# A change to a kernel

A Trainium2 kernel in raw Bass. Each change is traced through the code before it is run; then its result is given, and at the end why.

## The inputs

From the reference program:

~~~python
D_MODEL = 1024
BATCH = 1
SEQ = 128
DEPTH = 2
DEC_BATCH = 1
DEC_SEQ = 128
PAST_LEN = 128
GRID_W = 64
N_EVEN = (DEPTH + 1) // 2
N_ODD = DEPTH // 2
H_A = 8
DK_A = 64
DV_A = 64
CHUNK = 16
H_B = 8
Q_RANK = 256
KV_RANK = 128
D_NOPE = 64
D_ROPE = 32
DV_B = 64
ROPE_BASE = 10000.0
Q_BLOCK = 128
H_C = 16
N_C = 64
W_LORA = 64
A_LORA = 64
G_LORA = 128
D_FF = 2816
N_EXPERTS = 8
TOP_K = 2
D_FF_EXPERT = 2816
EPS = 1e-6
GN_EPS = 64e-5
HGRN_SIZES = (H_A * DK_A, H_A * DK_A, H_A * DK_A, H_A * DV_A, H_A * DV_A)
MLA_SIZES = (Q_RANK, KV_RANK, D_ROPE)
P_EVEN = sum(HGRN_SIZES) + sum(MLA_SIZES)
MIX_EVEN = H_A * DV_A + H_B * DV_B
kernel_name = 'hybrid_hgrn2_mla_rwkv7_prefix_dit'
~~~

The reference program's inputs, by name, type and shape:

~~~text
x_prompt: float32 [1, 128, 1024]
x_sample: float32 [1, 128, 1024]
cache_ckv: float32 [1, 1, 128, 128]
cache_krope: float32 [1, 1, 128, 32]
state_hgrn: float32 [1, 1, 2, 8, 64, 64]
state_rwkv: float32 [1, 1, 2, 16, 64, 64]
c: float32 [1, 1024]
c_ctx: float32 [1024]
ada_w: float32 [2, 1024, 6144]
ada_b: float32 [2, 6144]
norm_gains: float32 [2, 4, 1024]
ev_w_in: float32 [1, 1024, 2976]
hgrn_lb_logits: float32 [1, 2, 512]
hgrn_norm: float32 [1, 64]
mla_q_norm: float32 [1, 256]
mla_w_q_up: float32 [1, 256, 768]
mla_kv_norm: float32 [1, 128]
mla_w_kv_up: float32 [1, 128, 1024]
ev_w_out: float32 [1, 1024, 1024]
rw_mu: float32 [1, 6, 1024]
rw_w_r: float32 [1, 1024, 1024]
rw_w_k: float32 [1, 1024, 1024]
rw_w_v: float32 [1, 1024, 1024]
rw_w_o: float32 [1, 1024, 1024]
rw_w0: float32 [1, 2, 1024]
rw_w1: float32 [1, 2, 1024, 64]
rw_w2: float32 [1, 2, 64, 1024]
rw_a0: float32 [1, 1024]
rw_a1: float32 [1, 1024, 64]
rw_a2: float32 [1, 64, 1024]
rw_g1: float32 [1, 1024, 128]
rw_g2: float32 [1, 128, 1024]
rw_k_k: float32 [1, 1024]
rw_k_a: float32 [1, 1024]
rw_r_k: float32 [1, 1024]
rw_ln_w: float32 [1, 1024]
rw_ln_b: float32 [1, 1024]
ffn_w_gate: float32 [1, 1024, 2816]
ffn_w_up: float32 [1, 1024, 2816]
ffn_w_down: float32 [1, 2816, 1024]
moe_router: float32 [1, 1024, 8]
moe_w_gate: float32 [1, 8, 1024, 2816]
moe_w_up: float32 [1, 8, 1024, 2816]
moe_w_down: float32 [1, 8, 2816, 1024]
~~~

## The kernel

This version passes the check below. Parts that the changes do not touch are left out, as marked.

~~~python
import math
from contextlib import ExitStack, contextmanager
import concourse.bass as bass
import numpy as np
from concourse import mybir
F32 = mybir.dt.float32
I32 = mybir.dt.int32
U8 = mybir.dt.uint8
ALU = mybir.AluOpType
ACT = mybir.ActivationFunctionType
AX = mybir.AxisListType
P = 128
D = 1024
KC = D // P
NST = 2
TW = 256
WARM_TAIL, WARM_HEAD = 1, 6
RING = 11
FT = 2816 // TW
NE = 8
CAP = 86
UNITS = NE + 5
HB = 22
ROWS, LOOPS = 4, 5
UT = 3 * HB
# ... lines 26 to 34 left out
ADA_TILES = 4
# ... lines 36 to 41 left out
N_FFN = N_ADA1 + 3 * ADA_TILES
N_ADA2 = N_FFN + 3 * FT
N_ODD = N_ADA2 + 3 * ADA_TILES
N_V = N_ODD + 12
N_G2 = N_V + 4
N_ODD_OUT = N_G2 + 1
N_ADA3 = N_ODD_OUT + 4
N_MOE = N_ADA3 + ADA_TILES + 1
ADA_ORDER = (0, 1, 2, 3, 4, 6, 7, 5, 8, 9, 10, 11)
ADA_FIRST = ([0, ADA_TILES] + [N_ADA + ADA_TILES * n for n in range(-1, 2)] + [N_ADA1 + ADA_TILES * n for n in range(3)] +
# ... lines 52 to 64 stand in the diff
    return ADA_FIRST[n] + ADA_TILES
def gate_taken(t):
    return 2 * t + 1 if t < 2 else 3 * t
def up_taken(t):
# ... lines 69 to 89 stand in the diff
NPV = 274
C_ID, C_TRI, C_BLK, C_COS, C_SIN, C_ONE, C_STRIP = 0, 128, 640, 768, 800, 832, 833
C_TOK = C_STRIP + NE
C_BASE = C_TOK + NST
NCST = C_BASE + 2
def constants():
    c = np.zeros((P, NCST), np.float32)
    i = np.arange(P)
    row, col = i[:, None], i[None, :]
    c[:, C_ID:C_ID + P] = row == col
    c[:, C_ONE] = 1
    c[:, C_STRIP:C_STRIP + NE] = row % 32 == np.arange(NE)[None, :]
    c[:, C_TOK:C_TOK + NST] = row + P * np.arange(NST)[None, :]
    c[:, C_BASE:C_BASE + 2] = (2 * NST * P + row) * np.array([[1, -1]])
# ... lines 104 to 106 left out
        at = C_TRI + P + a * 3 * DH
# ... lines 108 to 112 left out
    inv = (1.0 / (np.float32(10000.0) ** (np.arange(8, dtype=np.float32) / 8))).astype(np.float32)
    ar = (i // GRID_W).astype(np.float32)[:, None] * inv
    ac = (i % GRID_W).astype(np.float32)[:, None] * inv
    ang = np.concatenate([ar, ar, ac, ac], 1)
    sign = np.tile(np.repeat(np.array([-1.0, 1.0], np.float32), 8), 2)
    c[:, C_COS:C_COS + 32] = np.cos(ang)
    c[:, C_SIN:C_SIN + 32] = np.sin(ang) * sign
    m = np.zeros((P, MASKS, P), np.float32)
# ... lines 121 to 123 left out
        m[:, 2 * l + 1] = same & ((row >> l) % 2 == 1) & ((col >> l) % 2 == 0)
    return c, m.reshape(P, -1)
def program(nc, t, out):
    ctx = ExitStack()
    with ctx:
        def sb(name, shape, dt=F32):
            return ctx.enter_context(nc.sbuf_tensor(name, shape, dt))
        sems = {}
        def sem(name):
            if name not in sems:
# ... lines 134 to 139 stand in the diff
        GB = sb("gb", [P, NST, D])
        W = [sb(f"w{i}", [P, 2048]) for i in range(10)]
        CST = sb("cst", [P, NCST])
        MSK = sb("msk", [P, MASKS * P], U8)
        PV = sb("pv", [P, NPV])
        SHIFTS = [sb(f"mod{l}", [P, 2, KC, NST]) for l in range(2)]
        AGS = [sb(f"ag{l}", [P, 4, KC, NST]) for l in range(2)]
        CT = sb("ct", [P, KC * NST + 30])
        SM = sb("sm", [P, 200])
        banks = ctx.enter_context(nc.psum_tensor("banks", [P, 4096], F32))
# ... lines 150 to 153 left out
        before = CST[:, C_TRI:C_TRI + P]
        def sided(x, level, side):
            w = 1 << level
            if len(x.shape) == 3:
# ... lines 158 to 169 left out
        AT = [W[7], W[8]]
# ... lines 171 to 207 left out
        SGM = [fm(W[4]), fm(W[5])]
# ... lines 209 to 219 left out
        spare = lambda k: ring[:, FREE[k], :]
# ... lines 221 to 224 left out
        BD = [b[:, 1024:1536].rearrange("p (d s n) -> p d s n", d=2, s=2) for b in DECAYED]
        KDC = [b[:, 1536:2048].rearrange("p (d s n) -> p d s n", d=2, s=2) for b in DECAYED]
# ... lines 227 to 238 left out
        EE = W[7][:, 516:1032].rearrange("p (a n) -> p a n", a=4)
# ... lines 240 to 248 left out
        def four(lo):
            return banks[:, lo * 512:(lo + 2) * 512].rearrange("p (g n) -> p g n", g=4)
# ... lines 251 to 262 left out
        XS_MADE = {name: n + 2 for n, name in enumerate("kwagrv")}
# ... lines 264 to 269 left out
        HID = [W[j // 4][:, (j % 4) * 512:(j % 4 + 1) * 512] for j in range(FT)]
        HID_SUMS = [W[3 + j // 4][:, (j % 4) * 512:(j % 4 + 1) * 512] for j in range(FT)]
# ... lines 272 to 284 left out
        TBL = sb("tbl", [P, 16], I32)
# ... lines 286 to 311 left out
        def shifted_by(u, prev, k, c):
            return u * k + c if prev is None or c >= 0 else prev * k + (k + c)
        class Counts:
# ... lines 315 to 319 left out
            def so_far(self, name):
                if self.i is None:
# ... lines 322 to 337 left out
        class Walk:
            def __init__(self):
                self.n, self.due = 0, [0] * RING
            def next(self, loads=1):
                s = slot_of(self.n)
                self.n += 1
                self.due[s] += 16 * loads
                return s, self.due[s]
        block = ctx.enter_context(nc.Block())
        @block.sync
        def _(sp):
            walk = Walk()
            def tile(parts):
                n = walk.n
                s, _ = walk.next(len(parts))
                if n >= RING:
                    sp.wait_ge(sem("tile_used"), tile_before(n) + 1)
                for dst, src in parts:
                    sp.dma_start(dst(ring[:, s, :]), src).then_inc(sem(f"slot{s}"), 16)
            def laid(src, n=KC * TW):
                return (lambda slot: slot[:, 0:n], src[:, 0:n])
            def whole(a, n, src, parts=P):
                return (lambda slot: slot[0:parts, a:a + n], src)
# ... lines 361 to 365 left out
            def hidden(wg, wu, wd):
                for j in range(FT):
                    tile([laid(wg[j])])
                    tile([laid(wu[j])])
                for j in range(FT):
# ... lines 371 to 398 left out
            tile([whole(0, 1024, t["rw_a2"][0], 64)])
            for n in range(2, 4):
                tile([laid(t["rw_w_r"][n])])
            for n in range(4):
                tile([laid(t["rw_w_v"][n])])
            tile([whole(0, 1024, t["rw_g2"][0])])
            for n in range(4):
                tile([laid(t["rw_w_o"][n])])
            ada_group(11)
# ... lines 408 to 427 stand in the diff
            sp.wait_ge(sem("table"), 1)
            with sp.Fori(NE - 1, sp.value_load(TBL[0:1, UNITS:UNITS + 1], min_val=NE, max_val=UNITS)) as u:
                expert_tiles(u, sp.value_load(TBL[0:1, bass.ds(u, 1)], min_val=0, max_val=NE - 1))
            for n in range(4):
                h, st = divmod(n, 2)
                sp.wait_ge(sem("x"), 6 + n + 1)
                sp.dma_start(out[("y_prompt", "y_sample")[st]][0][:, h * 512:(h + 1) * 512],
                             X[:, st, h * 512:(h + 1) * 512]).then_inc(sem("stored_y"), 16)
            sp.wait_ge(sem("stored_y"), 64)
        @block.gpsimd
        def _(pool):
# ... lines 439 to 441 left out
            def load(dst, src, ev):
                pool.dma_start(dst, src).then_inc(sem(ev), 16)
# ... lines 444 to 461 left out
            for d in range(2):
                pool.wait_ge(sem("heads_copied"), 4 + d + 1)
                for h in range(2):
                    dst = out["new_hgrn"][0, 0, d].rearrange("(c h) k v -> h k c v", h=2)[h]
                    pool.dma_start(dst, SH[64 * h:64 * h + 64, d, :, 64 * h:64 * h + 64]).then_inc(sem("stored_hgrn"), 16)
# ... lines 467 to 471 left out
            pool.wait_ge(sem("tile_used"), N_V - RING + 1)
# ... lines 473 to 475 left out
            def stored_states(i):
                pool.wait_ge(sem("so"), i + 1)
                for d, hp in enumerate(HALVES):
                    dst = out["new_rwkv"][0, 0, d].rearrange("(c h) v k -> c v h k", h=2)[i]
                    pool.dma_start(dst, SO[hp, :].rearrange("v (h k) -> v h k", h=2)).then_inc(sem("stored_rwkv"), 16)
            stored_states(0)
            for ln, dst in (("rw_ln_w", LN_GAIN), ("rw_ln_b", LN_BIAS)):
                for h in range(2):
                    load(dst[h], t[ln][0][h * 512:(h + 1) * 512].partition_broadcast(P), "ln_in")
# ... lines 485 to 493 left out
            last = pool.value_load(TBL[0:1, UNITS + 1:UNITS + 2], min_val=NE - 1, max_val=UNITS - 1)
            with pool.Fori(1, units) as u:
# ... lines 496 to 498 left out
                pool.indirect_dma_start(SUMS[:, :], bass.IndirectOffsetOnAxis(ap=SLOT_ROW[0:CAP, 0:1], axis=0),
                                        YG[0:CAP, :], None).then_inc(sem("rows_written"), 16)
            pool.wait_ge(sem("rows_written"), rows_written(last))
# ... lines 502 to 506 left out
        def _(pe):
            mm, tr = nc.tensor.matmul, nc.tensor.transpose
            walk = Walk()
            def arrived(loads=1, i=None, per=0):
                s, due = walk.next(loads)
                pe.wait_ge(sem(f"slot{s}"), due if i is None else i * per + due)
                return ring[:, s, :]
# ... lines 514 to 520 left out
            def products(src, w, feature_major, n=TW):
                b = target()
                for a in range(2):
                    for k in range(KC):
                        if feature_major:
                            ins = mm(b[:, a * TW:(a + 1) * TW], w[:, k, a * P:(a + 1) * P], src[:, k, :],
                                     start=k == 0, stop=k == KC - 1)
                        else:
                            ins = mm(b[:, a * TW:a * TW + n], src[:, k, a * P:(a + 1) * P], w[:, k, 0:n],
                                     start=k == 0, stop=k == KC - 1)
                ins.then_inc(sem("tile_used"), 1)
            def tile_product(src, feature_major, n=TW):
                w = arrived()[:, 0:KC * n].rearrange("p (k n) -> p k n", k=KC)
                products(src, w, feature_major, n)
            def free_slot():
                pe.drain().then_inc(sem("tile_used"), 1)
# ... lines 537 to 539 left out
            def ada_tile(n, j):
                if n == 4 and j == 0:
                    pe.wait_ge(sem("ada_sums"), n)
                w = arrived()[:, :].rearrange("p (k n) -> p k n", k=2)
# ... lines 544 to 547 left out
                ins.then_inc(sem("tile_used"), 1)
# ... lines 549 to 575 left out
            def turn(src, k, base=0, ready=None):
                for h in range(2):
                    if ready:
                        pe.wait_ge(sem(ready), h + 1)
                    for st in range(NST):
                        for c in range(4):
                            ins = tr(bank[base + 2 * st + h][:, c * P:(c + 1) * P], src(4 * h + c, st), ident)
# ... lines 583 to 585 left out
            pe.sem_inc(sem("tile_used0"), N_MOE)
# ... lines 587 to 598 left out
            def half(p, a):
                n = TW if EVEN_ORDER[p] < 11 else 160
                if a == 0:
                    held["w"] = arrived()[:, 0:KC * n].rearrange("p (k n) -> p k n", k=KC)
# ... lines 603 to 615 left out
                if a:
                    ins.then_inc(sem("tile_used"), 1)
                    proj[0] = p + 1
            taken = [0]
# ... lines 620 to 626 left out
            def level(lv, d, pair):
                n = taken[0]
                taken[0] += 1
# ... lines 630 to 634 left out
                    pe.wait_ge(sem("at"), n - 1)
                for j in range(4):
                    seg = ((4 * d + 2 * pair) * 2 + j) * P
                    for tile in level_tiles(lv, d, n):
                        for h, hp in enumerate(HALVES):
# ... lines 640 to 643 left out
                            if j == 3 and tile is level_tiles(lv, d, n)[-1]:
# ... lines 645 to 661 left out
            for p in range(2):
                half(p, 0)
                half(p, 1)
            half(2, 0)
            level(0, 0, 0)
            half(2, 1)
            level(1, 0, 0)
            for n in range(6):
                half(3 + n // 2, n % 2)
                level(2 + n, 0, 0)
                level(n, 1, 0)
            half(6, 0)
            level(6, 1, 0)
            level(0, 0, 1)
            half(6, 1)
# ... lines 677 to 679 left out
            for n in range(6):
                half(7 + n // 2, n % 2)
                level(2 + n, 0, 1)
                level(1 + n, 1, 1)
            half(10, 0)
            level(7, 1, 1)
            half(10, 1)
            pe.wait_ge(sem("at"), 8 * 4)
            pe.wait_ge(sem("proj_copied"), 10)
            outputs_a(0)
            half(11, 0)
# ... lines 691 to 699 left out
            half(11, 1)
# ... lines 701 to 707 left out
            for n, src in enumerate((CC, CKN[:, 1, :], CKN[:, 0, :])):
                ins = tr(bank[7][:, n * P:(n + 1) * P], src, ident)
# ... lines 710 to 723 left out
            w = arrived()[:, 0:1536].rearrange("p (k n) -> p k n", k=2)
            pe.wait_ge(sem("latents_copied"), 1)
            pe.wait_ge(sem("heads_copied"), 6)
            for st in range(NST):
                for half in range(2):
                    b = bank[(1, 2, 3, 6)[2 * st + half]]
                    for k in range(2):
                        ins = mm(b[:, 0:384], CQT[:, k, st * P:(st + 1) * P], w[:, k, half * 384:(half + 1) * 384],
# ... lines 732 to 735 left out
            w = arrived()[:, 0:1024].rearrange("p (h m n) -> p h m n", h=HA, m=2)
# ... lines 737 to 815 left out
            def hidden():
                def gate_up(j):
                    tiles = [arrived()[:, :].rearrange("p (k n) -> p k n", k=KC) for _ in range(2)]
                    def block(a, half):
                        return lambda which, k: tiles[which][:, 4 * half + k, a * P:(a + 1) * P]
                    def summed(n):
                        return lambda which, k: weight_sums(2 * j + which, n)[:, k * P:(k + 1) * P]
                    def x(half, st):
                        return lambda k: HT[:, 4 * half + k, st * P:(st + 1) * P]
                    def x_sum(n):
                        return lambda k: X_SUMS[:, n, k * P:(k + 1) * P]
                    def product(r, lhs, rhs, first, done):
                        for which in range(2):
                            for k in range(4):
                                ins = mm(region(j, r)[:, which * P:(which + 1) * P], lhs(which, k), rhs(k),
                                         start=first and which == 0 and k == 0, stop=k == 3, skip_group_check=True)
                            if which or done == "tile_used":
                                ins.then_inc(sem(done), 1)
                    if j >= 2:
                        pe.wait_ge(sem("hid"), j - 1)
                    if j == 0:
                        pe.wait_ge(sem("ht0"), KC + 4)
                    product(0, block(0, 0), x(0, 0), True, "seven")
                    pe.wait_ge(sem("weight_sums"), 8 * j + 4)
                    pe.wait_ge(sem("x_sums"), 3)
                    product(1, summed(1), x_sum(1), True, "seven")
                    pe.wait_ge(sem("weight_sums"), 8 * j + 6)
                    if j == 1:
                        pe.wait_ge(sem("mod"), 8)
                    product(2, block(1, 0), x_sum(2), True, "seven")
                    if j == 0:
                        turn_mods(7)
                    if j:
                        pe.wait_ge(sem("hid"), j)
                    product(3, summed(0), x_sum(0), True, "seven")
                    if j == 0:
                        pe.wait_ge(sem("x_sums"), 4)
                    product(4, block(1, 1), x_sum(3), True, "seven")
                    pe.wait_ge(sem("p1_copied"), j + 1)
                    product(0, block(0, 1), x(1, 0), False, "seven")
                    pe.wait_ge(sem("weight_sums"), 8 * j + 8)
                    pe.wait_ge(sem("c22"), j + 1)
                    product(3, summed(2), x(1, 1), False, "tile_used")
                def down(n):
                    w = arrived()[:, :].rearrange("p (k h n) -> p k h n", k=2, h=2)
                    m = 2 * FT + n
                    h = lambda b: HID[n][:, b * P:(b + 1) * P]
                    hs = lambda b: HID_SUMS[n][:, b * P:(b + 1) * P]
                    def product(p, lhs, rhs):
                        ins = mm(bank[DOWN_BANK[p]][:, :], lhs, rhs, start=n == 0, stop=n == FT - 1)
                        if p == 3:
                            ins.then_inc(sem("tile_used"), 1)
                        elif n == FT - 1:
                            ins.then_inc(sem("down_done"), 1)
                    pe.wait_ge(sem("hid_sums"), n + 1 if n else FT - 1)
                    product(1, h(0), w[:, 0, 0, :])
                    pe.wait_ge(sem("weight_sums"), 8 * FT + 4 * n + 4)
                    product(6, hs(1), weight_sums(m, 1))
                    product(7, hs(2), w[:, 0, 1, :])
                    if n == 0:
                        pe.wait_ge(sem("hid"), FT)
                    product(5, hs(0), weight_sums(m, 0))
                    product(4, h(3), weight_sums(m, 2))
                    product(2, h(2), w[:, 1, 0, :])
                    product(3, hs(3), w[:, 1, 1, :])
                    if 1 <= n <= 4:
                        gates_part(1, n - 1, bank[6])
# ... lines 883 to 921 left out
            ins.then_inc(sem("tile_used"), 1)
# ... lines 923 to 950 left out
            s = arrived()
# ... lines 952 to 969 left out
            def half_v(n, a):
                if a == 0:
                    held["w"] = arrived()[:, :].rearrange("p (k n) -> p k n", k=KC)
# ... lines 973 to 981 left out
                if a:
                    ins.then_inc(sem("tile_used"), 1)
# ... lines 984 to 992 left out
            def t4(i, u):
# ... lines 994 to 999 left out
                src = (BD, KDC)[u // 2][i % 3]
                for d in range(2):
                    for half in (first(d), second(d)):
                        for h, hp in enumerate(HALVES):
                            to = bank[4 + h][half, 0:384].rearrange("p (a n) -> p a n", a=2)
                            if half == first(d):
                                ins = mm(to[:, :, DH - d * DH:3 * DH - d * DH], src[hp, d, st, half], NQ[i % 3][hp, d, st, :, :],
                                         start=True, stop=True)
                            else:
                                ins = mm(to[:, :, 2 * DH - 2 * d * DH:3 * DH - 2 * d * DH], src[hp, d, st, half],
                                         NQ[i % 3][hp, d, st, :, half], start=True, stop=True)
                            if d == 1 and half == second(d):
# ... lines 1012 to 1020 left out
            def z(i, lv):
# ... lines 1022 to 1026 left out
                for a in range(2):
                    for d in range(2):
                        at = a * 256 + d * DH
                        for st, to in enumerate(HALVES):
                            for h, hp in enumerate(HALVES):
# ... lines 1032 to 1035 left out
            def new_x(i, lv):
# ... lines 1037 to 1042 left out
                for a in range(2):
                    for d in range(2):
                        at = a * 256 + d * DH
                        for st, home in enumerate(HALVES):
                            for h, hp in enumerate(HALVES):
# ... lines 1048 to 1051 left out
            def turned_x(i, lv):
                pe.wait_ge(sem("ix"), 8 * i + 2 * lv)
                for d in range(2):
# ... lines 1055 to 1057 left out
                    ins.then_inc(sem("np"), 1)
            def last_p(i):
                pe.wait_ge(sem("zc"), 18 * i + 18)
                for d in range(2):
                    for a in range(2):
                        for h in range(2):
                            at = (4 * d + 2 * a + h) * DH
                            for to in HALVES:
                                ins = mm(bank[2][to, at:at + DH], IZ[to, d, 2 * h + a, :], IP[i % 2][to, d, a, h, :],
                                         start=True, stop=True)
                                if (d, a, h) == (1, 1, 1):
                                    ins.then_inc(sem("np"), 1)
            def right_side(i):
# ... lines 1071 to 1078 left out
                for d in range(2):
                    hp = second(d)
                    for part, q in enumerate((first(d), second(d))):
# ... lines 1082 to 1095 left out
            def solve(i, part):
# ... lines 1097 to 1099 left out
                for a in range(2):
                    for st, at in enumerate(HALVES):
# ... lines 1102 to 1179 left out
            def out_part(chunks):
# ... lines 1181 to 1185 left out
                if k == KC - 1:
                    ins.then_inc(sem("tile_used"), 1)
            def turned_keys(i):
                pe.wait_ge(sem("dl"), i + 1)
                pe.wait_ge(sem("m4"), 4 * min(i + 2, KC))
                for d in range(2):
                    for m, src in enumerate((BD[i % 3], KDC[i % 3])):
                        ins = mm(keys_bank(i)[:, (2 * d + m) * P:(2 * d + m + 1) * P], src[:, d, 0, :], DL[i % 2][:, d, :],
                                 start=True, stop=True)
                ins.then_inc(sem("trk_done"), 1)
            def last_states(i):
# ... lines 1197 to 1201 left out
                for h in range(2):
                    for m in range(2):
                        for d, hp in enumerate(HALVES):
# ... lines 1205 to 1226 left out
            for i in range(KC):
# ... lines 1228 to 1253 left out
                else:
                    held["g2"] = arrived()
# ... lines 1256 to 1295 left out
            held["out"] = arrived()[:, :].rearrange("p (k n) -> p k n", k=KC), target()
# ... lines 1297 to 1325 left out
            w = arrived()
# ... lines 1327 to 1372 left out
            gather(SEL0)
            due0 = list(walk.due)
            def unit(u, prev=None, rows=False):
                first_of_all = isinstance(u, int) and u == 0
                def taken(ins):
                    ins[0].then_inc(sem("tile_used0"), 1)
                    ins[1].then_inc(sem("tile_used"), 1)
                def across(b, w):
                    for k in range(KC):
                        ins = [mm(b[hp, 0:CAP], w[:, k, hp], XG[:, k, :], start=k == 0, stop=k == KC - 1,
# ... lines 1383 to 1399 stand in the diff
                                  start=t == 0 and c % 4 == 0, stop=t == HB - 1, skip_group_check=True) for hp in HALVES]
                        if prev is not None and t == HB - 1 and c % 4 == 3:
                            ins[0].then_inc(sem("last_down"), 1)
                            ins[1].then_inc(sem("last_down"), 1)
                    if prev is None or t < HB - 1:
                        taken(ins)
                def outputs_turned():
                    if first_of_all:
                        return
# ... lines 1409 to 1420 stand in the diff
                if not rows:
                    for st in range(NST):
                        ins = tr(bank[6][0:CAP, st * P:(st + 1) * P], SEL[:, st, :], ident)
                    ins.then_inc(sem("selt_done"), 1)
                elif not first_of_all:
# ... lines 1426 to 1435 stand in the diff
                    pe.wait_ge(sem("sel"), u + 2)
# ... lines 1437 to 1443 stand in the diff
            last = pe.value_load(TBL[0:1, UNITS + 1:UNITS + 2], min_val=NE - 1, max_val=UNITS - 1)
            prev = pe.value_load(TBL[0:1, UNITS + 2:UNITS + 3], min_val=NE - 2, max_val=UNITS - 2)
            with pe.Fori(1, last) as u:
                unit(u, rows=True)
            unit(last, prev)
            for h in range(2):
                pe.wait_ge(sem("last_y"), h + 1)
                for c in range(4 * h, 4 * h + 4):
                    ins = tr(bank[6 + h][0:CAP, (c % 4) * P:(c % 4 + 1) * P], YT[:, c, :], ident)
                ins.then_inc(sem("last_turned"), 1)
# ... lines 1454 to 1459 left out
        def _(act):
# ... lines 1461 to 1464 left out
            def load(dst, src, ev):
                act.dma_start(dst, src).then_inc(sem(ev), 16)
# ... lines 1467 to 1474 left out
            for n, name in enumerate(("rw_a0", "rw_k_k", "rw_k_a", "rw_r_k")):
# ... lines 1476 to 1482 left out
            def square(src, junk, st):
                A(junk, src, ACT.Square, accum_out=SM[:, st:st + 1]).then_inc(made("sumsq"), 1)
# ... lines 1485 to 1487 left out
            def root():
                sq[0] += 1
                act.wait_ge(sem("sumsq"), so_far("sumsq"))
                A(SM[:, 4:6], SM[:, 0:2], ACT.Sqrt, scale=1.0 / D, bias=EPS1).then_inc(sem("root"), 1)
# ... lines 1492 to 1502 left out
            def norm_o():
                for st in range(NST):
                    square(O[:, st, :], W[9][:, st * D:(st + 1) * D], st)
                root()
            def take_out(tile, n):
                take(O[:, :, n * TW:(n + 1) * TW], tile + n, src=halves)
# ... lines 1509 to 1512 left out
            def root_of_parts(n):
                sq[0] += 1
                act.wait_ge(sem("meansq"), n)
                A(SM[:, 4:6], SM[:, 2:4], ACT.Sqrt, scale=1.0 / D, bias=EPS1).then_inc(sem("root"), 1)
# ... lines 1517 to 1534 left out
            def filled(tile):
                if tile is None:
                    low[0] += 1
                    act.wait_ge(sem("proj_done"), low[0])
                else:
                    act.wait_ge(sem("tile_used"), tile + 1)
            def take(dst, tile, func=ACT.Copy, n=512, src=None, **kw):
# ... lines 1542 to 1545 left out
                A(dst, b[:, 0:n] if src is None else src(b), func, **kw).then_inc(sem("proj_copied"), 1)
            halves = lambda b: b[:, :].rearrange("p (s n) -> p s n", s=NST)
            def take_sums(n):
                act.wait_ge(sem("tile_used"), ada_taken(n))
# ... lines 1550 to 1559 left out
            def take_gates(p, dst):
                proj[0] += 1
                filled(N_EVEN_IN + p)
                at = slice(dst, dst + 512)
                A(FB[0][:, at], even_bank(p)[:, :], ACT.Sigmoid)
                A(KG[:, at], even_bank(p)[:, :], ACT.Sigmoid, scale=-1.0).then_inc(sem("proj_copied"), 1)
            def take_even(p, dst, src, func=ACT.Copy):
                proj[0] += 1
                filled(N_EVEN_IN + p)
                A(dst, src(even_bank(p)), func).then_inc(sem("proj_copied"), 1)
# ... lines 1570 to 1636 left out
            for j in range(FT):
# ... lines 1638 to 1640 left out
                act.wait_ge(sem("hid"), j)
# ... lines 1642 to 1648 left out
            for i, n in enumerate((3, 2, 0, 1)):
# ... lines 1650 to 1666 left out
            def take_v(n):
                if n == 0:
                    act.wait_ge(sem("nkn"), 1)
                filled(N_V + n)
                A(V1[:, :, n * TW:(n + 1) * TW], halves(bank[7 - n % 2]), ACT.Copy).then_inc(sem("v_copied"), 1)
            def biased(dst, col):
# ... lines 1673 to 1675 left out
                A(dst[:, 0, :], bank[p % 4][:, 0:TW], ACT.Sigmoid, bias=PV[:, col:col + 1])
                A(dst[:, 1, :], bank[p % 4][:, TW:2 * TW], ACT.Sigmoid, bias=PV[:, col + 1:col + 2]).then_inc(sem("proj_copied"), 1)
# ... lines 1678 to 1681 left out
            take(MA[0:64, :], None, src=lambda b: b[0:64, 0:TW])
# ... lines 1683 to 1728 left out
            def take_turned(i, lv):
                for d in range(2):
                    act.wait_ge(sem("np"), 10 * i + 2 * lv)
# ... lines 1732 to 1760 left out
            def take_gated(lo, hi, at):
                n = (hi - lo) * P
                src = banks[:, 0:2 * 512].rearrange("p (b n) -> p b n", b=2)[:, :, at * P:at * P + n]
                A(YG1[:, lo:hi, :].rearrange("p c (s n) -> p s c n", s=NST), src.rearrange("p b (c n) -> p b c n", n=P),
                  ACT.Copy).then_inc(sem("mt"), 1)
            def var_root(lo, hi):
                act.wait_ge(sem("var"), {5: 3, KC - 1: 4, KC: 5}[hi])
                A(SM[:, 128 + 4 * lo:128 + 4 * hi], SM[:, 128 + 4 * lo:128 + 4 * hi], ACT.Sqrt, scale=1.0 / DH,
# ... lines 1769 to 1854 left out
            def unit(u, prev=None, rows=False):
                def taken(at):
                    act.wait_ge(sem("tile_used0"), at)
                    act.wait_ge(sem("tile_used"), at)
                def silu(t, at, mixed):
                    taken(at)
                    act.wait_ge(sem("hid"), mixed)
                    A(SILU[:, t % 2, :], bank[t % 2][:, 0:CAP], ACT.Silu).then_inc(sem("silu"), 1)
                silu(0, u * UT + (N_MOE + gate_taken(0)), u * HB + (FT - 1))
# ... lines 1864 to 1869 left out
                silu(1, u * UT + (N_MOE + gate_taken(1)), u * HB + FT)
# ... lines 1871 to 1873 left out
                with act.Fori(0, LOOPS) as i:
                    for t in range(2, 2 + ROWS):
# ... lines 1876 to 1885 left out
            last = act.value_load(TBL[0:1, UNITS + 1:UNITS + 2], min_val=NE - 1, max_val=UNITS - 1)
# ... lines 1887 to 1891 left out
            act.wait_ge(sem("rows_written"), rows_written(last))
# ... lines 1893 to 1906 left out
        def _(dve):
# ... lines 1908 to 1989 left out
            taken = [0]
# ... lines 1991 to 1997 left out
            def level(lv, d, pair):
# ... lines 1999 to 2004 left out
                    dve.wait_ge(sem("at"), n)
                for h in range(2):
                    got = bank[2 + 2 * (n % 2) + h][:, :].rearrange("p (j n) -> p j n", j=4)
                    dst = AT[d][:, (2 * h + pair) * 512:(2 * h + pair + 1) * 512].rearrange("p (j n) -> p j n", j=4)
# ... lines 2009 to 2016 left out
                ins.then_inc(sem("at"), 1)
# ... lines 2018 to 2161 left out
            arrays = {}
            def weights(m):
                n = N_FFN + m
                dve.wait_ge(sem(f"slot{slot_of(n)}"), 16 * (n // RING + 1))
                if m >= 4:
                    dve.wait_ge(sem("tile_used"), n - 3)
# ... lines 2168 to 2186 left out
            def down_sums(n, first=0, last=4):
# ... lines 2188 to 2191 left out
                for i in range(first, last):
                    if i:
                        dve.wait_ge(sem("weight_sums"), 8 * FT + 4 * n + i)
# ... lines 2195 to 2220 left out
            def summed(out, got, other, ev):
                v.tensor_tensor(out, got, other, ALU.add).then_inc(made(ev), 1)
            pair = lambda b: b[:, 0:256]
            two = lambda b: b[:, 0:256].rearrange("p (w n) -> p w n", w=2)
            both = lambda x: x.rearrange("p (w n) -> p w n", w=2)
# ... lines 2226 to 2232 left out
            for j in range(FT):
# ... lines 2234 to 2258 left out
                dve.wait_ge(sem("tile_used"), N_FFN + 2 * j + 2)
# ... lines 2260 to 2263 left out
                v.tensor_tensor(HID[j][:, P:].rearrange("p (b n) -> p b n", b=3), SIL[:, P:].rearrange("p (b n) -> p b n", b=3),
                                CB[:, :, 1, :], ALU.mult).then_inc(sem("hid"), 1)
                dve.wait_ge(sem("hid"), j + 1)
# ... lines 2267 to 2278 left out
            dve.wait_ge(sem("p1_copied"), FT + 1)
# ... lines 2280 to 2292 left out
            dve.wait_ge(sem("tile_used"), N_ADA2)
# ... lines 2294 to 2309 left out
            half = lambda x, h: x[:, h * D:(h + 1) * D]
            def differences(h):
# ... lines 2312 to 2316 left out
                v.scalar_tensor_tensor(half(Of, h), half(Of, h), 0.5, half(HTf, h), ALU.mult, ALU.subtract).then_inc(made("dve_chain"), 1)
# ... lines 2318 to 2358 left out
            def sums(i):
                base = decay_sums(i)
                for n in range(4):
                    d, st = n // 2, n % 2
                    src = SGM[d][:, i, st * P:(st + 1) * P]
                    if d == 0:
                        v.tensor_tensor_scan(CS[:, n, 1:P + 1], ones, src, 0.0, ALU.mult, ALU.add).then_inc(made("dve_chain"), 1)
# ... lines 2366 to 2384 left out
            def end_decay(i):
                if i >= 2:
                    dve.wait_ge(sem("trk_done"), i - 1)
                for d in range(2):
                    last = EE[:, 2 * d, P:P + 1] if d == 0 else EE[:, 2 * d, 0:1]
# ... lines 2390 to 2412 left out
            def start_inverse(i, d):
# ... lines 2414 to 2416 left out
                for h, hp in enumerate(HALVES):
                    for st, to in enumerate(HALVES):
# ... lines 2419 to 2434 left out
            def last_wider(i):
                dve.wait_ge(sem("np"), 10 * i + 10)
# ... lines 2437 to 2460 left out
            def pairs(x, lo, hi):
                return x[:, 256 * lo:256 * hi].rearrange("p (g n) -> p g n", n=DH)
            def stat(lo, hi):
                return SM[:, 128 + 4 * lo:128 + 4 * hi]
            def spread(lo, hi):
                return stat(lo, hi).unsqueeze(2).to_broadcast([P, 4 * (hi - lo), DH])
            def step(ins, ev="dve_chain"):
                ins.then_inc(made(ev), 1)
                dve.wait_ge(sem(ev), so_far(ev))
            VB = W[3][:, :].rearrange("p (c s n) -> p c s n", c=KC, s=NST)
            def by_chunk(halves, lo, hi):
                x = halves[lo // 4][:, lo % 4 * P:lo % 4 * P + (hi - lo) * P]
                return x.rearrange("p (c n) -> p c n", n=P).unsqueeze(2).to_broadcast([P, hi - lo, NST, P])
# ... lines 2474 to 2477 left out
            def biased_values(lo, hi):
                dve.wait_ge(sem("ln_in"), 64)
                step(v.tensor_tensor(VB[:, lo:hi], VB[:, lo:hi], by_chunk(LN_BIAS, lo, hi), ALU.add))
            def sums_of_outputs(lo, hi):
                dve.wait_ge(sem("y_copy"), hi)
                step(v.tensor_reduce(stat(lo, hi), pairs(W[0], lo, hi), AX.X, ALU.add))
            def from_mean(lo, hi):
                y = pairs(W[0], lo, hi)
                step(v.scalar_tensor_tensor(y, spread(lo, hi), -1.0 / DH, y, ALU.mult, ALU.add))
            def squares(lo, hi):
                y = pairs(W[0], lo, hi)
                step(v.tensor_tensor(pairs(W[2], lo, hi), y, y, ALU.mult))
            def sums_of_squares(lo, hi, ev="var"):
                step(v.tensor_reduce(stat(lo, hi), pairs(W[2], lo, hi), AX.X, ALU.add), ev)
            def scaled(lo, hi):
                dve.wait_ge(sem("ln_in"), 64)
                step(v.tensor_tensor(Y1[:, lo:hi], Y1[:, lo:hi], by_chunk(LN_GAIN, lo, hi), ALU.mult))
            def normed(lo, hi):
                dve.wait_ge(sem("var_root"), {5: 3, KC - 1: 4, KC: 5}[hi])
                step(v.reciprocal(stat(lo, hi), stat(lo, hi)))
                y = pairs(W[0], lo, hi)
                step(v.tensor_tensor(y, y, spread(lo, hi), ALU.mult))
            def with_values(lo, hi):
                step(v.tensor_tensor(Y1[:, lo:hi], Y1[:, lo:hi], VB[:, lo:hi], ALU.add))
            def gate_outputs(h, st):
                lo, hi = (4, KC - 1) if h else (0, 4)
                dve.wait_ge(sem("proj_done"), LOW_ODD + (4 - st if h else st + 1))
                y = Y1[:, lo:hi, st, :]
                v.tensor_tensor(y, y, GATED_BANKS[h, st][:, 0:(hi - lo) * P].rearrange("p (c n) -> p c n", n=P),
# ... lines 2507 to 2668 left out
            def tokens_of(tokens, u, ev):
                at = slice(u, u + 1) if isinstance(u, int) else bass.ds(u, 1)
                v.scalar_tensor_tensor(tokens[:, :, 0:1], SECONDU[:, :, at], float(NST * P),
                                       CST[:, C_TOK:C_TOK + NST].unsqueeze(2), ALU.mult, ALU.add).then_inc(made(ev), 1)
                v.tensor_copy(tokens[:, :, 2:3], GTU[:, :, at]).then_inc(made(ev), 1)
                dve.wait_ge(sem(ev), so_far(ev))
# ... lines 2675 to 2719 left out
            def mixed(t, silu, at):
                dve.wait_ge(sem("silu"), silu)
                dve.wait_ge(sem("tile_used0"), at)
                dve.wait_ge(sem("tile_used"), at)
                v.tensor_tensor(HIDU[:, t % 2, :], SILU[:, t % 2, :], bank[2 + t % 2][:, 0:CAP],
                                ALU.mult).then_inc(sem("hid"), 1)
            def next_selection(u, rows_next=False):
                at = slice(u + 1, u + 2) if isinstance(u, int) else bass.ds(u + 1, 1)
# ... lines 2728 to 2749 left out
            def first_unit():
                for t in range(HB):
                    mixed(t, FT + t + 1, N_MOE + up_taken(t))
# ... lines 2753 to 2768 left out
            def unit(u, prev=None, rows=False):
                dve.wait_ge(sem("tile_used0"), u * UT + N_MOE)
                dve.wait_ge(sem("tile_used"), u * UT + N_MOE)
                copy_y("y_copied")
                mixed(0, u * HB + (FT + 1), u * UT + (N_MOE + up_taken(0)))
                if not rows:
                    at = slice(u, u + 1) if isinstance(u, int) else bass.ds(u, 1)
                    v.tensor_copy(GT1, GTU[:, :, at].rearrange("p s a -> p (s a)")).then_inc(made("dve_chain"), 1)
                    dve.wait_ge(sem("dve_chain"), so_far("dve_chain"))
                mixed(1, u * HB + (FT + 2), u * UT + (N_MOE + up_taken(1)))
                if prev is None:
                    next_selection(u, rows)
                for t in range(2, HB):
                    mixed(t, u * HB + (FT + t + 1), u * UT + (N_MOE + up_taken(t)))
                    if t == HB // 2 and rows:
                        slot_rows(u, bank[6])
                    if t == HB // 2 and prev is not None:
# ... lines 2786 to 2794 left out
            last = dve.value_load(TBL[0:1, UNITS + 1:UNITS + 2], min_val=NE - 1, max_val=UNITS - 1)
            prev = dve.value_load(TBL[0:1, UNITS + 2:UNITS + 3], min_val=NE - 2, max_val=UNITS - 2)
            with dve.Fori(1, last) as u, in_loop(u, NE - 1, per_rows):
                unit(u, rows=True)
            with counts.in_last(prev, NE - 1, per_rows):
                unit(last, prev)
# ... lines 2801 to 2817 left out
            v.tensor_scalar(SM[:, 2:4], SQ4[:, 0:2], 1.0 / D, EPS, ALU.mult, ALU.add).then_inc(sem("meansq"), 1)
# ... lines 2819 to 2821 left out
            rstd()
            for n in range(4):
                st = n % 2
                dve.wait_ge(sem("gated"), 6 + n + 1)
                v.scalar_tensor_tensor(piece(X, n), piece(TO, n), SM[:, 6 + st:7 + st], piece(X, n),
                                       ALU.mult, ALU.add).then_inc(sem("x"), 1)
_INS = ["x_prompt", "x_sample", "cache_ckv", "cache_krope", "state_hgrn", "state_rwkv", "c", "c_ctx", "ada_w", "ada_b",
        "norm_gains", "ev_w_in", "hgrn_norm", "mla_q_norm", "mla_w_q_up", "mla_kv_norm", "mla_w_kv_up", "ev_w_out",
        "rw_mu", "rw_w_r", "rw_w_k", "rw_w_v", "rw_w_o", "rw_w0", "rw_w1", "rw_w2", "rw_a0", "rw_a1", "rw_a2", "rw_g1",
        "rw_g2", "rw_k_k", "rw_k_a", "rw_r_k", "rw_ln_w", "rw_ln_b", "ffn_w_gate", "ffn_w_up", "ffn_w_down",
# ... lines 2832 to 2840 stand in the diff
    return np.stack([np.pad(x, ((0, 0), (0, KC * TW - x.shape[1]))) for x in tiles])
def row_tiles(w):
    return w.reshape(-1, 2, P, D).transpose(0, 2, 1, 3).reshape(-1, P, 2 * D)
def kernel(**inputs):
    import concourse.bacc as _bacc
    from concourse.bass_utils import run_bass_kernel_spmd as _run
    nc = _bacc.Bacc("TRN2", target_bir_lowering=False, num_devices=1)
    arrays = {name: np.ascontiguousarray(inputs[name]) for name in _INS}
    arrays["cst"], arrays["msk"] = constants()
    arrays["zeros"] = np.zeros((1, D), np.float32)
    for name in ("ev_w_in", "ev_w_out", "ffn_w_gate", "ffn_w_up", "rw_w_k", "rw_w_r", "rw_w_v", "rw_w_o"):
        arrays[name] = column_tiles(arrays[name][0])
    arrays["moe_router"] = arrays["moe_router"][0].reshape(KC, P, NE).transpose(1, 0, 2).reshape(P, KC * NE)
    arrays["ffn_w_down"] = row_tiles(arrays["ffn_w_down"][0])
    arrays["ada_w"] = np.concatenate([row_tiles(w[:, a:a + D]) for w in arrays["ada_w"] for a in range(0, 6 * D, D)])
    w1, a1, g1 = arrays.pop("rw_w1")[0], arrays.pop("rw_a1")[0], arrays.pop("rw_g1")[0]
# ... lines 2857 to 2863 stand in the diff
    out = {name: nc.dram_tensor(f"out_{name}", shape, F32, kind="ExternalOutput").ap() for name, shape in _OUTS}
    t["sums"] = nc.dram_tensor("sums", (2 * NST * P + CAP, D), F32).ap()
    program(nc, t, out)
    r = _run(nc, [{f"in_{name}": a for name, a in arrays.items()}], core_ids=[0])
    return tuple(r.results[0][f"out_{name}"] for name, _ in _OUTS)
~~~

## The check

Each version is built for the chip and then run in the instruction-level simulator with its race detector on. The run must end, and the outputs must be finite and agree with the reference within bounds. A version can fail by a data race, a semaphore race, a deadlock, NaN or inf, wrong values, a read of memory that it has not written, or a refusal by the build. The simulator fills memory that was never written with NaN and refuses most reads of bytes that still belong to an earlier tile.

## Change 1, to the kernel above

~~~diff
--- before.py
+++ after.py
@@ -52,13 +52,10 @@
              [N_ADA2 + ADA_TILES * n for n in range(3)] + [N_ADA3])
 FREE = [(N_V + n) % RING for n in range(5)]
 ROUND = [(N_V + 5 + n) % RING for n in range(6)]
-EXPERTS = FREE + ROUND[2:] + ROUND[:2]
 def slot_of(m):
     if m < N_V:
         return m % RING
-    if m < N_MOE:
-        return ROUND[(m - N_V) % 6]
-    return EXPERTS[(m - N_MOE) % RING]
+    return ROUND[(m - N_V) % 6]
 def tile_before(m):
     return m - 6 if N_V <= m < N_MOE else m - RING
 def ada_taken(n):
@@ -69,21 +66,16 @@
     return gate_taken(t) + 1
 def down_taken(t):
     return 5 + 3 * t if t < HB - 1 else UT
-UNIT_TILES = [("gu", 0), ("gu", 1), ("d", 0)]
-for _t in range(2, HB):
-    UNIT_TILES += [("gu", _t), ("d", _t - 1)]
-UNIT_TILES += [("d", HB - 1)]
-def moe_slot(kind, t):
-    if kind == "gu":
-        return EXPERTS[t if t < 2 else 3 + 2 * ((t - 2) % ROWS)]
-    return EXPERTS[2 if t in (0, HB - 1) else 4 + 2 * ((t - 1) % ROWS)]
-def moe_free(kind, t):
-    taken = up_taken if kind == "gu" else down_taken
-    if kind == "gu":
-        return taken(t) - UT if t < 2 else taken(t - ROWS) if t >= 2 + ROWS else taken(t + ROWS * (LOOPS - 1)) - UT
-    if t in (0, HB - 1):
-        return taken(t) - UT
-    return taken(t - ROWS) if t > ROWS else taken(t + ROWS * (LOOPS - 1)) - UT
+TILE_CELLS = (16, 19, 0, 9, 12, 3)
+LAST_CELL = 15
+FIRST_FREE = (N_V + 4, N_V + 5, N_V + 6, N_V + 10, N_V + 12, N_V + 13)
+LAST_FREE = N_V + 12
+def place(t):
+    return t if t < 2 else 2 + (t - 2) % ROWS
+def tile_free(t):
+    if t < 2:
+        return (up_taken(0), down_taken(0))[t] - UT
+    return down_taken(t - ROWS - 1) if t >= 2 + ROWS else down_taken(t + ROWS * (LOOPS - 1) - 1) - UT
 MODS = {0: 2, 2: 5, 3: 8, 5: 11}
 MODS_GATES = (3, 8, 11, 12)
 ADAB, COND, GAIN, MU, W0, A0, KK, KA, RK, QN = 0, 96, 112, 176, 224, 240, 248, 256, 264, 272
@@ -134,6 +126,7 @@
                 sems[name] = ctx.enter_context(nc.semaphore(name))
             return sems[name]
         ring = sb("ring", [P, RING, KC * TW])
+        cells = ring[:, :, :].rearrange("p r n -> p (r n)")
         X = sb("x", [P, NST, D])
         HT = sb("ht", [P, KC, NST * P])
         O = sb("o", [P, NST, D])
@@ -408,20 +401,17 @@
             tile([laid(t["moe_router"], KC * NE)])
             sp.wait_ge(sem("y"), 2 * KC)
             sp.wait_ge(sem("trk_done"), KC)
+            def expert_tile(cell, src, at, ev):
+                sp.wait_ge(sem("tile_used"), at)
+                sp.wait_ge(sem("tile_used0"), at)
+                n = src.shape[-1]
+                sp.dma_start(cells[:, cell * D:cell * D + n], src).then_inc(sem(ev), 16)
             def expert_tiles(u, e):
-                for n, (kind, b) in enumerate(UNIT_TILES):
-                    slot = ring[:, moe_slot(kind, b), :]
-                    if kind == "gu":
-                        dst, src = slot, t["moe_gu"][bass.ds(e, 1), b].rearrange("a p n -> (a p) n")
-                    else:
-                        dst = slot[:, D:2 * D] if b == HB - 1 else slot[:, 0:D]
-                        src = t["moe_w_down"][0][bass.ds(e, 1), b * P:(b + 1) * P, :].rearrange("a k n -> (a k) n")
-                    free = n - RING + 1 if u is None and n < RING else moe_free(kind, b)
-                    at = N_MOE + free if u is None else u * UT + (N_MOE + free)
-                    sp.wait_ge(sem("tile_used"), at)
-                    sp.wait_ge(sem("tile_used0"), at)
-                    last = kind == "d" and b == HB - 1
-                    sp.dma_start(dst, src).then_inc(sem("slot_last" if last else f"slot{moe_slot(kind, b)}"), 16)
+                tiles = lambda t_, lo, hi: t["moe_w"][bass.ds(e, 1), t_, :, lo:hi].rearrange("a p n -> (a p) n")
+                for n in range(HB):
+                    at = FIRST_FREE[n] if u is None and n < 2 + ROWS else (0 if u is None else u * UT) + (N_MOE + tile_free(n))
+                    expert_tile(TILE_CELLS[place(n)], tiles(n, 0, 3 * D if n else 2 * D), at, f"slot{place(n)}")
+                expert_tile(LAST_CELL, tiles(0, 2 * D, 3 * D), LAST_FREE if u is None else u * UT + N_MOE, "slot_last")
             expert_tiles(None, 0)
             with sp.Fori(1, NE - 1) as u:
                 expert_tiles(u, u)
@@ -1383,17 +1373,16 @@
                                   skip_group_check=True) for hp in HALVES]
                     taken(ins)
                 def gate_up(t, due, between=lambda: None):
-                    slot = moe_slot("gu", t)
-                    pe.wait_ge(sem(f"slot{slot}"), due)
-                    w = ring[:, slot, :].rearrange("p (w k n) -> p w k n", w=2, k=KC)
+                    pe.wait_ge(sem(f"slot{place(t)}"), due)
+                    at = TILE_CELLS[place(t)] * D
+                    w = cells[:, at:at + 2 * D].rearrange("p (w k n) -> p w k n", w=2, k=KC)
                     across(bank[t % 2], w[:, 0])
                     between()
                     across(bank[2 + t % 2], w[:, 1])
-                def down(t, arrived, due, hid):
-                    pe.wait_ge(sem(arrived), due)
+                def down(t, hid):
                     pe.wait_ge(sem("hid"), hid)
-                    half = D if t == HB - 1 else 0
-                    w = ring[:, moe_slot("d", t), half:half + D]
+                    at = (LAST_CELL if t == HB - 1 else TILE_CELLS[place(t + 1)] + 2) * D
+                    w = cells[:, at:at + D]
                     for c in range(KC):
                         ins = [mm(bank[4 + c // 4][hp, (c % 4) * CAP:(c % 4 + 1) * CAP],
                                   w[:, c * P + hp.start:c * P + hp.stop], HIDU[:, t % 2, :],
@@ -1409,12 +1398,12 @@
                     pe.wait_ge(sem("y_copied"), u * 2)
                     pe.sem_inc(sem("settled"), 1)
                     turn_y("y_turned")
-                def once(slot):
-                    return u * 16 + (due0[slot] + 16)
+                def once(n):
+                    return u * 16 + (due0[n] + 16)
                 pe.wait_ge(sem("xg"), u * 2 + 2)
-                gate_up(0, once(moe_slot("gu", 0)), outputs_turned)
-                gate_up(1, once(moe_slot("gu", 1)))
-                down(0, f"slot{moe_slot('d', 0)}", once(moe_slot("d", 0)), u * HB + (FT + 1))
+                gate_up(0, once(0), outputs_turned)
+                gate_up(1, once(1))
+                down(0, u * HB + (FT + 1))
                 if not first_of_all:
                     pe.wait_ge(sem("unit_yg"), u * 2)
                     pe.sem_inc(sem("settled"), 1)
@@ -1426,10 +1415,8 @@
                     slots(bank[6], SEL, TOKENS)
                 with pe.Fori(0, LOOPS) as i:
                     for t in range(2, 2 + ROWS):
-                        slot, slot_d = moe_slot("gu", t), moe_slot("d", t - 1)
-                        gate_up(t, u * (16 * LOOPS) + i * 16 + (due0[slot] + 16))
-                        down(t - 1, f"slot{slot_d}", u * (16 * LOOPS) + i * 16 + (due0[slot_d] + 16),
-                             u * HB + i * ROWS + (FT + t))
+                        gate_up(t, u * (16 * LOOPS) + i * 16 + (due0[place(t)] + 16))
+                        down(t - 1, u * HB + i * ROWS + (FT + t))
                 if not first_of_all:
                     pe.wait_ge(sem("selt"), u + 1)
                 if prev is None:
@@ -1437,7 +1424,8 @@
                     if first_of_all:
                         slots(bank[0], SEL0, TOKENS0)
                     gather(SEL)
-                down(HB - 1, "slot_last", u * 16 + 16, u * HB + (FT + HB))
+                pe.wait_ge(sem("slot_last"), u * 16 + 16)
+                down(HB - 1, u * HB + (FT + HB))
             unit(0, rows=True)
             pe.wait_ge(sem("selt"), 1)
             pe.wait_ge(sem("table"), 1)
@@ -2832,9 +2820,10 @@
         "moe_router", "moe_w_gate", "moe_w_up", "moe_w_down"]
 _OUTS = [("y_prompt", (1, 128, 1024)), ("y_sample", (1, 128, 1024)), ("new_ckv", (1, 1, 128, 128)),
          ("new_krope", (1, 1, 128, 32)), ("new_hgrn", (1, 1, 2, 8, 64, 64)), ("new_rwkv", (1, 1, 2, 16, 64, 64))]
-def gate_and_up(gate, up):
+def expert_tiles(gate, up, down):
     both = np.stack([gate[0], up[0]], axis=1).reshape(NE, 2, KC, P, HB, P)
-    return np.ascontiguousarray(both.transpose(0, 4, 3, 1, 2, 5)).reshape(NE, HB, P, 2 * KC * P)
+    both = both.transpose(0, 4, 3, 1, 2, 5).reshape(NE, HB, P, 2 * KC * P)
+    return np.concatenate([both, np.roll(down[0].reshape(NE, HB, P, D), 1, axis=1)], axis=3)
 def column_tiles(w):
     cuts = [w[:, a:a + TW] for a in range(0, w.shape[1], TW)]
     tiles = [c.reshape(KC, P, -1).transpose(1, 0, 2).reshape(P, -1) for c in cuts]
@@ -2857,7 +2846,7 @@
     by_rows = lambda w: w.reshape(KC, P, -1).transpose(1, 0, 2).reshape(P, -1)
     down = np.concatenate([by_rows(np.concatenate([w1[0], w1[1]], axis=1)), by_rows(a1)], axis=1)
     arrays["rw_down"] = np.stack([down, np.pad(by_rows(g1), ((0, 0), (0, 512)))])
-    arrays["moe_gu"] = gate_and_up(arrays.pop("moe_w_gate"), arrays.pop("moe_w_up"))
+    arrays["moe_w"] = expert_tiles(*(arrays.pop(f"moe_w_{name}") for name in ("gate", "up", "down")))
     arrays = {name: np.ascontiguousarray(a) for name, a in arrays.items()}
     t = {name: nc.dram_tensor(f"in_{name}", a.shape, mybir.dt.from_np(a.dtype), kind="ExternalInput").ap()
          for name, a in arrays.items()}
~~~

### Trace

1. The diff, hunk by hunk.
 - Constants: `EXPERTS` goes and `slot_of` always maps past `N_V` into `ROUND`.
 - Schedule: `UNIT_TILES`, `moe_slot` and `moe_free` become `TILE_CELLS`, `LAST_CELL`, `FIRST_FREE`, `LAST_FREE`, `place` and `tile_free`.
 - Memory: `cells` is a flat view of `ring`, 22 cells of 1024 floats per partition.
 - SP queue: 22 loads of up to 3*D per expert plus one into `LAST_CELL`, incrementing `slot0`..`slot5` and `slot_last`.
 - PE: `gate_up` and `down` read `cells`; `down` loses its arrival wait except for the last one.
 - PE: `once(n)` and the loop index `due0` by place.
 - Host: `moe_w` joins gate, up and a rolled down; three inputs are popped into it.

2. Host layout. `both` is (8, 22, 128, 2048) and the rolled `down` is (8, 22, 128, 1024), so `moe_w` is (8, 22, 128, 3072). `np.roll(..., 1, axis=1)` puts down block t-1 into tile t, and block 21 into tile 0. `down(t)` reads `TILE_CELLS[place(t + 1)] + 2`, which for t=0 is tile 1's third cell and for t=20 tile 21's. `down(21)` reads cell 15, filled by `tiles(0, 2 * D, 3 * D)`. The right blocks meet the right reads.

3. Cells and extents. Tile 0 takes cells 16,17; place 1 takes 19-21; place 2 takes 0-2; place 3 takes 9-11; place 4 takes 12-14; place 5 takes 3-5; the last takes 15. Nothing overlaps, and 21 is the last cell of 22. Cells 6, 7, 8 and 18 are unused and never read by `gate_up` or `down`.

4. Steady-state reuse. PE order is gate_up(0), gate_up(1), down(0), then gate_up(t), down(t-1). With `gate_taken(2)` = 6, up is 7 and `down_taken(1)` = 8.
 - Tile 6 overwrites tile 2, whose last reader is down(1); `down_taken(6 - 5)` = 8 covers it.
 - Tile 21 overwrites tile 17, whose last reader is down(16); `down_taken(16)` covers it.
 - Tile 2 of the next unit overwrites tile 18; `down_taken(2 + 16 - 1) - UT` is down(17).
 - Tile 1 waits for down(0) of the previous unit, tile 0 for up(0), and the last cell for all 66.
 Every overwrite is behind its last reader on both `tile_used` sems.

5. Does `down` need the arrival wait it lost? down(t-1) runs after gate_up(t), which waited for `slot{place(t)}`. The third cell arrives in that same DMA, so that wait closes it. down(0) follows gate_up(1) likewise.

6. Counts. Places 2 to 5 each receive 20/4 = 5 loads a unit, matching `u * (16 * LOOPS) + i * 16`. Places 0 and 1 receive one each, matching `u * 16`. The base `due0` is `list(walk.due)` after the router tile. The arithmetic agrees with the increments.

7. Memory in the first unit. The line giving `N_ADA1` is left out, so N_V modulo 11 must come from the constants. From the printed sums, `N_G2` = N_V+4, out tiles are N_V+5..8, ada N_V+9..12, router N_V+13, and `N_MOE` = N_V+14. Place 3 covers ring slots 4 (upper) and 5, and waits N_V+10; place 4 covers slots 6 and 7 and waits N_V+12; place 5 covers slots 1 (upper) and 2 and waits N_V+13. These waits fit exactly if `FREE` is slots 8,9,10,0,1 and `ROUND` is 2..7, so N_V modulo 11 = 8.
 Then slots 4,5 last held N_V+8,N_V+9; slots 6,7 held N_V+10,N_V+11; slot 2 held N_V+12; the router sits in slot 3, cells 6,7, which no expert tile touches.
 The bytes of the `ROUND` slots are guarded. The `FREE` slots carry `spare` data, whose readers are partly left out. Their old waits reached N_V+8, and the router load ahead on SP already waited `tile_before` = N_V+7, that is tile_used >= N_V+8. That ordering is therefore not weakened.

8. Are the semaphores guarded as well as the bytes? The old code incremented `slot{moe_slot(...)}`, the semaphore of the ring slot it overwrote, so the byte wait also covered the count. The new code increments `slot{place(n)}`, with no tie to the overwritten slot. The last earlier users are:
 - `slot0`, `slot1`: tiles from before N_V, long taken.
 - `slot2`: tile N_V+12, slot `ROUND[12 % 6]` = 2.
 - `slot3`: router N_V+13, slot `ROUND[1]` = 3.
 - `slot4`: N_V+8; expert tile 4 waits N_V+12, so the taking is past.
 - `slot5`: N_V+9; expert tile 5 waits N_V+13, also past.
 That leaves slot2 and slot3.

9. slot2 followed through. SP issues tile N_V+12 after tile_used >= N_V+7, with `.then_inc(sem("slot2"), 16)`. It issues the router after N_V+8. It then waits for `y` and `trk_done`, loads expert tiles 0 and 1 at N_V+4 and N_V+5, and issues expert tile 2 at `FIRST_FREE[2]` = N_V+6, already implied. That DMA also increments slot2 by 16.
 PE takes N_V+12 with `pe.wait_ge(sem("slot2"), due)`. Nothing requires that wait to have passed, or that load to have landed, before expert tile 2 is issued: tile_used N_V+13 would be needed and only N_V+8 is known.
 Could `y` or `trk_done` supply it? Their use for rwkv outputs and states precedes the out tiles; some of those lines are left out, but the in-order walk needs neither to follow ada tile N_V+12, and the printed `FIRST_FREE[5]` = N_V+13 shows that later takings still need their own waits.

10. Does the queue order the two DMAs? The Trainium skill's DMA page says completion is not FIFO per issuing engine, and that two DMAs in flight sharing one semaphore let a wait pass on the later one's early engine increments. So sixteen counts can mix N_V+12's and expert tile 2's. The wait at `due` can then be met before the ada weights land.

11. slot3 likewise. The router load is issued after N_V+8; expert tile 3 is issued after `FIRST_FREE[3]` = N_V+10. PE waits slot3 for the router only after tiles N_V+10..12. Between those points the two DMAs share slot3 with no order, and the router wait can be met by expert data.

12. Remaining places. `cells` operands are SBUF reads with partition in dim 0, legal for matmul. No cycle is seen: each SP wait names PE work that needs only earlier loads. The removed slot semaphores 6..10 have no leftover expert waits in the printed lines.

13. Weighing. Layout, reuse and counts hold. The fault is in the first unit: `slot2` and `slot3` receive expert increments while the last ada tile's and the router's own waits on them may still be pending. It is unordered on the printed lines whatever the timing, so the race detector should report a semaphore race at slot2, or slot3, before any wrong value shows. The remaining uncertainty is the left-out `N_ADA1` and the lines around `y`.

Verdict before the run: it fails with a semaphore race (chance of passing: 13 in 100).

### Result

The version failed with a semaphore race.

~~~text
SemaphoreRace: PE (I-6719) waits for semaphore $102 slot2 >= 208, which can be met by SP (I-280) (incremented it to 208) and also by SP (I-293) (incremented it to 224): on hardware the wait may pass after either.
~~~

## Trying a fix

Step 9 found it: PE I-6719 is the `slot2` wait (208) for tile N_V+12, SP I-280 its load, and SP I-293 expert tile 2, raising the count to 224. Step 11's `slot3` slip is the same. Semaphores of older, taken tiles cure both without delaying loads.

~~~diff
--- before.py
+++ after.py
@@ -69,4 +69,5 @@
 TILE_CELLS = (16, 19, 0, 9, 12, 3)
 LAST_CELL = 15
+PLACE_SLOTS = FREE + ROUND[2:3]
 FIRST_FREE = (N_V + 4, N_V + 5, N_V + 6, N_V + 10, N_V + 12, N_V + 13)
 LAST_FREE = N_V + 12
@@ -411,5 +412,5 @@
                 for n in range(HB):
                     at = FIRST_FREE[n] if u is None and n < 2 + ROWS else (0 if u is None else u * UT) + (N_MOE + tile_free(n))
-                    expert_tile(TILE_CELLS[place(n)], tiles(n, 0, 3 * D if n else 2 * D), at, f"slot{place(n)}")
+                    expert_tile(TILE_CELLS[place(n)], tiles(n, 0, 3 * D if n else 2 * D), at, f"slot{PLACE_SLOTS[place(n)]}")
                 expert_tile(LAST_CELL, tiles(0, 2 * D, 3 * D), LAST_FREE if u is None else u * UT + N_MOE, "slot_last")
             expert_tiles(None, 0)
@@ -1374,5 +1375,5 @@
                     taken(ins)
                 def gate_up(t, due, between=lambda: None):
-                    pe.wait_ge(sem(f"slot{place(t)}"), due)
+                    pe.wait_ge(sem(f"slot{PLACE_SLOTS[place(t)]}"), due)
                     at = TILE_CELLS[place(t)] * D
                     w = cells[:, at:at + 2 * D].rearrange("p (w k n) -> p w k n", w=2, k=KC)
@@ -1400,5 +1401,5 @@
                     turn_y("y_turned")
                 def once(n):
-                    return u * 16 + (due0[n] + 16)
+                    return u * 16 + (due0[PLACE_SLOTS[n]] + 16)
                 pe.wait_ge(sem("xg"), u * 2 + 2)
                 gate_up(0, once(0), outputs_turned)
@@ -1416,5 +1417,5 @@
                 with pe.Fori(0, LOOPS) as i:
                     for t in range(2, 2 + ROWS):
-                        gate_up(t, u * (16 * LOOPS) + i * 16 + (due0[place(t)] + 16))
+                        gate_up(t, u * (16 * LOOPS) + i * 16 + (due0[PLACE_SLOTS[place(t)]] + 16))
                         down(t - 1, u * HB + i * ROWS + (FT + t))
                 if not first_of_all:
~~~

The five `FREE` semaphores last served tiles before N_V, and `ROUND[2]` served N_V+8; every first expert load on them waits for a later taking. Both sides and `due0` use one mapping, so counts per place are unchanged. No byte wait moves. The main risk is a second fault in the first unit, such as a left-out reader of `spare` data still using cells of the `FREE` slots. Chance of passing: 82 in 100.

The patched version passed the check.

The run confirms that the expert loads no longer race on these semaphores; the patched version was not run on a chip. The patch cures the fault, adds no wait and gives up no part of the change. `slot3` was never reported, so no run tested its half alone. Raising the entries of `FIRST_FREE` for places 2 and 3 to N_V + 13 and N_V + 14 would also mend it, but would issue those loads later.

## Why change 1 failed

The rule is the one on the Trainium skill's DMA page: with two DMAs in flight on one semaphore, a wait can pass before the first has landed. A later increment is safe once it is ordered after that wait, or after the increments that the wait counted.

The kernel before the change tied each `slot{moe_slot(...)}` to the ring slot being freed, so one wait guarded the bytes and the count. A chip could read stale ada weights (not run).

The trace in hindsight. The verdict was right. Step 9, with step 10's completion rule, decided it and named the reported pair.

Step 7 inferred N_V modulo 11 = 8 around a left-out line; the reported `slot2` fits it. Step 9 rested partly on left-out lines around `y` and `trk_done`; the message settles that they do not order the pair.

Step 11's second fault, the router's `slot3`, was not reported; by the same rule it is likely real, and the patched version lacks it because no expert load increments `slot3`. The byte reuse of steps 4 and 7 is unchanged in the patched version, which passed.

To carry over. When ring loads are moved to new cells, check the arrival semaphore apart from the bytes: the order before each first new load must also prove that the last earlier wait on that same semaphore has passed, or that the increments it counts have arrived.
